# A change to a kernel

A Trainium2 kernel in raw Bass. Each change is traced through the code before it is run; then its result is given, and at the end why.

## The inputs

From the reference program:

~~~python
D_MODEL = 1024
BATCH = 1
SEQ = 1024
DEPTH = 1
D_FF = 2816
GLA_HEADS = 4
GLA_DK = D_MODEL // 2
GLA_DV = D_MODEL
GLA_HK = GLA_DK // GLA_HEADS
GLA_HV = GLA_DV // GLA_HEADS
GLA_GATE_RANK = 16
GLA_GATE_NORMALIZER = 16.0
GLA_CHUNK = 64
CONV_DIM = D_MODEL
CONV_WIDTH = 31
SPLIT_SIZES = (GLA_DK, GLA_DK, GLA_DV, GLA_GATE_RANK, GLA_DV, 2 * CONV_DIM, 2 * D_MODEL)
SPLIT_POINTS = tuple(int(s) for s in np.cumsum(SPLIT_SIZES)[:-1])
MIX_IN_WIDTH = int(sum(SPLIT_SIZES))
EPS = 1e-6
kernel_name = "hybrid_gla_conformer_conv_macaron"
_drawn_inputs = setup_inputs
def setup_inputs(seed: int = 0) -> dict:
    key = jax.random.key(seed)
    ks = jax.random.split(key, 24)
    f32 = jnp.float32
    L = DEPTH
    def nrm(k, shape, scale):
        return jax.random.normal(k, shape, f32) * scale
    def gain(k, shape):
        return 1.0 + 0.05 * jax.random.normal(k, shape, f32)
    return {
        "x": jax.random.normal(ks[0], (BATCH, SEQ, D_MODEL), f32),
        "ffn1_pre_g": gain(ks[1], (L, D_MODEL)),
        "ffn1_w_in": nrm(ks[2], (L, D_MODEL, 2 * D_FF), D_MODEL ** -0.5),
        "ffn1_w_out": nrm(ks[3], (L, D_FF, D_MODEL), D_FF ** -0.5),
        "ffn1_post_g": gain(ks[4], (L, D_MODEL)),
        "mix_pre_g": gain(ks[5], (L, D_MODEL)),
        "w_mix_in": nrm(ks[6], (L, D_MODEL, MIX_IN_WIDTH), D_MODEL ** -0.5),
        "gla_w_gate_up": nrm(ks[7], (L, GLA_GATE_RANK, GLA_DK), GLA_GATE_RANK ** -0.5),
        "gla_b_gate": nrm(ks[8], (L, GLA_DK), 0.1),
        "gla_norm_g": gain(ks[9], (L, GLA_HV)),
        "gla_w_proj": nrm(ks[10], (L, GLA_DV, D_MODEL), GLA_DV ** -0.5),
        "conv_dw_w": nrm(ks[11], (L, CONV_WIDTH, CONV_DIM), CONV_WIDTH ** -0.5),
        "conv_dw_b": nrm(ks[12], (L, CONV_DIM), 0.02),
        "conv_ln_g": gain(ks[13], (L, CONV_DIM)),
        "conv_ln_b": nrm(ks[14], (L, CONV_DIM), 0.02),
        "conv_w_proj": nrm(ks[15], (L, CONV_DIM, D_MODEL), CONV_DIM ** -0.5),
        "w_mix_out": nrm(ks[16], (L, D_MODEL, D_MODEL), D_MODEL ** -0.5),
        "mix_post_g": gain(ks[17], (L, D_MODEL)),
        "ffn2_pre_g": gain(ks[18], (L, D_MODEL)),
        "ffn2_w_in": nrm(ks[19], (L, D_MODEL, 2 * D_FF), D_MODEL ** -0.5),
        "ffn2_w_out": nrm(ks[20], (L, D_FF, D_MODEL), D_FF ** -0.5),
        "ffn2_post_g": gain(ks[21], (L, D_MODEL)),
    }
def setup_inputs(seed=0):
    import zlib
    import numpy as np
    out = dict(_drawn_inputs(seed))
    spreads = {}
    factors = {'conv_dw_b': 2.878, 'conv_ln_b': 5.617, 'ffn2_post_g': 3.473}
    for name, (base, spread) in spreads.items():
        noise = np.random.default_rng([zlib.crc32(name.encode()), seed]).standard_normal(out[name].shape)
        drawn = base * np.exp(spread * noise) if base else spread * noise
        out[name] = __import__('jax').numpy.asarray(drawn.astype(out[name].dtype))
    for name, factor in factors.items():
        out[name] = (out[name] * factor).astype(out[name].dtype)
    return out
~~~

## The kernel

This version passes the check below. Parts that the changes do not touch are left out, as marked.

~~~python
import concourse.bass as bass
from concourse import mybir
from contextlib import ExitStack
D, SEQ, DFF = 1024, 1024, 2816
HEADS, DK, DV, RANK = 4, 128, 256, 16
TAPS = 31
EPS = 1e-6
P = 128
KT = D // P
TT = SEQ // P
HALF = SEQ // 2
FPAIRS = DFF // P // 2
C_Q, C_K, C_V = 0, HEADS * DK, 2 * HEADS * DK
C_LR = C_V + HEADS * DV
# ... lines 15 to 24 left out
S_GP = S_HEAD + 8 * HEADS
# ... lines 26 to 33 left out
U_HEAD = U_LR2
U_GP = U_HEAD + 16 * HEADS
U_CP = U_GP + 8
# ... lines 37 to 41 left out
G_LN = G_HEAD + 16 * HEADS
# ... lines 43 to 53 left out
J_OG0, J_OG1, J_QK, J_V, J_CA, J_CB, J_G0, J_G1 = range(8)
# ... lines 55 to 58 left out
def build(nc, x, ffn1_pre_g, ffn1_w_in, ffn1_w_out, ffn1_post_g, mix_pre_g, w_mix_in, gla_w_gate_up,
          gla_b_gate, gla_norm_g, gla_w_proj, conv_dw_w, conv_dw_b, conv_ln_g, conv_ln_b, conv_w_proj,
          w_mix_out, mix_post_g, ffn2_pre_g, ffn2_w_in, ffn2_w_out, ffn2_post_g, ident_c, masks_c, out):
    F32, FR, U8 = mybir.dt.float32, mybir.dt.float32r, mybir.dt.uint8
# ... lines 63 to 74 left out
    x1_d = scratch("x1_d", (P, TT, D))
    x2_d = scratch("x2_d", (P, TT, D))
    gate_d = scratch("gate_d", (2, KT, P, SEQ))
    ot_d = scratch("ot_d", (KT, P, SEQ))
    c_d = scratch("c_d", (KT, P, SEQ))
    m_d = scratch("m_d", (KT, P, SEQ))
    with ctx:
        BASE = -(-nc.sbuf_base // 32) * 32
        def at(name, kb, shape, dt=F32):
            return nc.alloc_sbuf_tensor_at(name, shape, dt, offset=BASE + int(kb * 1024))
        XH = at("XH", 0, [P, KT, SEQ], FR)
        XL = at("XL", 32, [P, KT, SEQ], FR)
# ... lines 87 to 89 left out
        FACC = at("FACC", 112, [P, TT * D])
        H = at("H", 144, [P, 2, 2, SEQ], FR)
        vec_rows = at("vec_rows", 184, [P, P])
        cw_rows = at("cw_rows", 185, [P, 2, P])
        mask_rows = at("mask_rows", 186, [P, 8, P])
        o_raw = at("o_raw", 160, [P, 2, D])
        o_h = at("o_h", 168, [P, 2, D], FR)
        o_l = at("o_l", 176, [P, 2, D], FR)
        xt = at("xt", 184, [P, 2, D])
        junk_s = [at("junk_s1", 196, [P, D]), at("junk_s2", 200, [P, D])]
        junk_w = [at("junk_w1", 160, [P, D]), at("junk_w2", 164, [P, D])]
        gB = at("gB", 192, [P, D])
        sgt = at("sgt", 196, [P, 2, 512])
        hf = at("hf", 200, [P, 2, 512])
        glrT = at("glrT", 112, [RANK, SEQ])
        b_sb = at("b_sb", 116, [P, SEQ])
        q_sb = at("q_sb", 120, [P, SEQ])
        k_sb = at("k_sb", 124, [P, SEQ])
        R = at("R", 128, [P, 3, SEQ])
        ON = at("ON", 128, [P, TT, DV])
        qb = at("qb", 140, [P, SEQ])
        kdT = at("kdT", 144, [P, SEQ])
        v_sb = at("v_sb", 148, [P, TT, DV])
        og = at("og", 156, [P, 2, SEQ])
        S_sb = at("S_sb", 164, [P, TT, DV])
        A_sb = at("A_sb", 172, [P, TT, P])
        ub = at("ub", 176, [P, 2, SEQ + TAPS - 1])
        acc = at("acc", 184.5, [P, 2, SEQ])
        tmp = at("tmp", 192.5, [P, 2, 2, 512])
        wgu = at("wgu", 200.5, [RANK, P])
        junk_o = at("junk_o", 202.5, [P, DV])
        CB = at("CB", 144, [P, KT, SEQ])
        OTF = at("OTF", 112, [P, KT - 2, SEQ])
        sq = at("sq", 176, [P, 2, SEQ])
        gt = at("gt", 184, [P, 2, 2, 512])
        mt = at("mt", 192, [P, 2, 2, 512])
        vr = at("vr", 200, [P, 2, 512])
        ident = at("ident", 204, [P, P])
        masks = at("masks", 204.5, [P, 8, P], U8)
        cw = at("cw", 205.5, [P, 8 * TAPS])
        cols = at("cols", 206.5, [P, 64])
        el = at("el", 206.75, [P, TT])
        st = at("st", 206.8125, [P, 32])
        half_c = at("half_c", 206.9375, [P, 8])
        one_c = at("one_c", 207, [P, 1])
        ones_m = at("ones_m", 207.0625, [P, P])
        PU = nc.alloc_psum_tensor("PU", [P, 2, 2, 512], F32)
        PG = nc.alloc_psum_tensor("PG", [P, 2, 1024], F32)
        def sem(name):
            return ctx.enter_context(nc.semaphore(name))
        raw_full = [sem("raw_full0"), sem("raw_full1")]
        w_hi, w_lo = sem("w_hi"), sem("w_lo")
        o_full = [sem("o_full0"), sem("o_full1")]
        o_hi, o_lo = sem("o_hi"), sem("o_lo")
        unit_done = sem("unit_done")
        unit_free = [sem("unit_free0"), sem("unit_free1")]
        g_done = sem("g_done")
        g_free = [sem("g_free0"), sem("g_free1")]
        sg_ready, h_hi, h_lo = sem("sg_ready"), sem("h_hi"), sem("h_lo")
        ident_in, mask_in, const_set, rows_in, rows_zero, cols_ps, cols_ready = [sem(n) for n in (
            "ident_in", "mask_in", "const_set", "rows_in", "rows_zero", "cols_ps", "cols_ready")]
        x_in = [sem(f"x_in{t}") for t in range(TT)]
        x_full = [sem("x_full0"), sem("x_full1")]
        gb_full, sq1, rs1, post_a, x_new = [sem(n) for n in ("gb_full", "sq1", "rs1", "post_a", "x_new")]
        x_stored = [sem(f"x_stored{t}") for t in range(TT)]
        sq2, rs2, xn_ready, xt_hi, pow_in = [sem(n) for n in ("sq2", "rs2", "xn_ready", "xt_hi", "pow_in")]
        wgu_full, lg_act, la_done, b_done, d_ready, e_ready, t_ready = [sem(n) for n in (
            "wgu_full", "lg_act", "la_done", "b_done", "d_ready", "e_ready", "t_ready")]
        qb_exp, qb_ready, el_ready, state_step, gla_zero = [sem(n) for n in (
            "qb_exp", "qb_ready", "el_ready", "state_step", "gla_zero")]
        o_sq, o_rs, pool_mul, conv_step, conv_free, ot_stored = [sem(n) for n in (
            "o_sq", "o_rs", "pool_mul", "conv_step", "conv_free", "ot_stored")]
        gate_stored = [sem("gate_stored0"), sem("gate_stored1")]
# ... lines 163 to 170 stand in the diff
        out_stored = sem("out_stored")
        block = ctx.enter_context(nc.Block())
        @block.sync
        def _(sp):
            def raw(s, par, parts):
                if isinstance(s, int):
                    if s >= 2:
# ... lines 178 to 195 left out
            def norm(q0, src, dst, done):
                for a in range(2):
                    sp.dma_start(xt[:, a, :], src[:, a, :]).then_inc(x_full[a], 16)
                for t in range(TT):
                    sp.wait_ge(x_new, q0 + t + 1)
                    sp.dma_start(dst[:, t, :], FACC[:, t * D:(t + 1) * D]).then_inc(done[t], 16)
                    if t + 2 < TT:
# ... lines 203 to 207 left out
            sp.dma_start(ident[:, :], ident_c).then_inc(ident_in, 16)
# ... lines 209 to 218 left out
            sp.dma_start(cw_rows[0:8 * TAPS - P, 1, :], cwv[P:8 * TAPS, :]).then_inc(rows_in, 16)
            load_x(range(4, TT))
# ... lines 221 to 235 left out
            def head(h, first):
# ... lines 237 to 240 left out
                one_block(s + J_OG1, par[J_OG1], wmv, C_OG + h * DV + P)
                if first:
                    two_blocks(s + J_QK, par[J_QK], wmv, C_Q + h * DK, wmv, C_K + h * DK)
                if first:
                    sp.wait_ge(unit_done, U_LR2)
# ... lines 246 to 248 left out
                if not first:
                    two_blocks(s + J_QK, par[J_QK], wmv, C_Q + h * DK, wmv, C_K + h * DK)
# ... lines 251 to 262 left out
            def store_c(h):
                for a in range(2):
                    sp.wait_ge(conv_free, 2 + 2 * h + a + 1)
                    sp.dma_start(c_d[ds(2 * h + a, 1), :, :].rearrange("a p t -> p a t"),
                                 acc[:, a:a + 1, :]).then_inc(c_stored[a], 16)
            head(0, True)
            with sp.Fori(1, HEADS) as h:
# ... lines 270 to 273 left out
            sp.wait_ge(ot_stored, 16 * (HEADS - 1))
            for k in range(KT - 2):
                sp.dma_start(OTF[:, k, :], ot_d[k, :, :]).then_inc(ot_full, 16)
            for a in range(2):
                sp.wait_ge(c_stored[a], 16 * (HEADS - 1))
            for k in range(KT - 2):
                sp.dma_start(CB[:, CPLACE[k], :], c_d[k, :, :]).then_inc(c_early, 16)
            store_c(HEADS - 1)
            for a in range(2):
                sp.wait_ge(c_stored[a], 16 * HEADS)
                sp.wait_ge(gate_stored[a], 32 * HEADS)
            def gates(n, which):
                f, half = n // 2 * 2, n % 2
                sp.dma_start(gt[:, n % 2, :, :],
# ... lines 288 to 294 stand in the diff
                    sp.wait_ge(ot_lo, KT + 2)
                    for k in (KT - 2, KT - 1):
                        sp.dma_start(CB[:, CPLACE[k], :], c_d[k, :, :]).then_inc(c_late, 16)
                if n in (1, 3):
                    s = S_GP + 2 + n // 2
                    wide(s, s % 2, wgv, (s - S_GP) * 2 * P)
                if n == 5:
                    wide(S_CP, S_CP % 2, wcv, 0)
            for i in range(4):
                for half in range(2):
                    n = 2 * i + half
                    if n < 2:
                        sp.wait_ge(unit_free[n], U_GP // 2 + 4)
                    else:
                        sp.wait_ge(mm_t, n - 1)
                    gates(n, 1)
                    sp.wait_ge(m_stored[half], 64)
                    sp.dma_start(mt[:, half, :, :],
# ... lines 313 to 332 left out
            for t in range(TT):
                sp.wait_ge(x_stored[t], 32)
            norm(16, x2_d, outv, [out_stored] * TT)
            sp.wait_ge(out_stored, 16 * TT)
        @block.tensor
        def _(pe):
# ... lines 339 to 346 left out
            def unit(u, p, s, par, half, nblk, ready=None, ks=range(KT), between=None):
                pe.wait_ge(w_lo, s + 1)
                pe.wait_ge(unit_free[p], u)
                tok = slice(half * HALF, (half + 1) * HALF)
                for b in range(nblk):
# ... lines 352 to 354 left out
                    last = dense(PU[:, p, b, :], lambda k: w_h[:, par, k, col], lambda k: w_l[:, par, k, col],
                                 lambda k: XH[:, k, tok], lambda k: XL[:, k, tok], ks, None if b else ready)
                last.then_inc(unit_done, 1)
            def v_unit(u, idx, s, par, half):
                pe.wait_ge(w_lo, s + 1)
                pe.wait_ge(unit_free[idx % 2], u)
                for j in range(4):
                    tok = slice((4 * half + j) * P, (4 * half + j + 1) * P)
                    last = dense(PU[:, idx % 2, j // 2, (j % 2) * DV:(j % 2 + 1) * DV],
                                 lambda k: XH[:, k, tok], lambda k: XL[:, k, tok],
                                 lambda k: w_h[:, par, k, :], lambda k: w_l[:, par, k, :])
                last.then_inc(unit_done, 1)
# ... lines 367 to 386 left out
            def transposes(banks, free, done, n, p0, half, fps):
                if fps[0] == 0:
                    pe.wait_ge(xn_ready, p0 + 4 * half + 4)
                for fp in fps:
                    pe.wait_ge(free[fp % 2], n // 2 + fp // 2)
                    for fi in range(2):
                        f = 2 * fp + fi
                        for j in range(4):
                            c = (4 * half + j) * D + f * P
                            last = pe.transpose(banks(fp % 2, fi)[:, j * P:(j + 1) * P], FACC[:, c:c + P], ident[:, :])
                    last.then_inc(done, 1)
            def u_transposes(u, p0, half, fps=range(4)):
                transposes(lambda p, b: PU[:, p, b, :], unit_free, unit_done, u, p0, half, fps)
# ... lines 400 to 403 left out
            def ffn(s0, u0, g0, hu0, o0, p0, next_first):
# ... lines 405 to 421 left out
                ab(0, filled(unit_free, u0 - 4))
# ... lines 423 to 444 left out
            pe.transpose(PG[:, 0, 0:P], vec_rows[:, :], ident[:, :])
            for i in range(2):
                last = pe.transpose(PG[:, 0, 512 + i * P:512 + (i + 1) * P], cw_rows[:, i, :], ident[:, :])
# ... lines 448 to 452 left out
            def head(h, first):
# ... lines 454 to 458 left out
                def level(lv, m):
                    g_wait(lv % 2, gf + 1 + lv // 2)
                    pe.wait_ge(t_ready, 8 * h + m + 1)
                    for c in range(TT):
# ... lines 463 to 467 left out
                if first:
# ... lines 469 to 471 left out
                    unit(U_LR2 // 2, 0, S_LR, S_LR % 2, 1, 1, filled(unit_free, U_N1B))
                    unit(U_LR2 // 2, 1, S_HEAD, S_HEAD % 2, 1, 1)
                    pe.wait_ge(unit_free[0], U_LR2 // 2 + 1)
# ... lines 475 to 480 left out
                for j in (J_OG0, J_OG1):
# ... lines 482 to 484 left out
                for half in range(2):
                    hu(J_QK, half)
# ... lines 487 to 490 left out
                for c in range(TT):
                    tok = slice(c * P, (c + 1) * P)
                    last = pe.transpose(PG[:, 1, tok], R[:, 0, tok], ident[:, :])
# ... lines 494 to 504 left out
                for c in range(TT):
# ... lines 506 to 510 left out
                for half in range(2):
                    pe.wait_ge(unit_free[half], u0 + J_V + 1)
                for half in range(2):
                    g_wait(half, gf + 5)
                    for c in range(4 * half, min(4 * half + 4, TT - 1)):
# ... lines 516 to 532 left out
                for dvt in range(2):
                    for c in range(TT):
                        last = pe.transpose(PG[:, dvt, c * P:(c + 1) * P], ON[:, c, dvt * P:(dvt + 1) * P], ident[:, :])
# ... lines 536 to 540 left out
            with pe.Fori(1, HEADS) as h:
                head(h, False)
            def gp(e, half, between=None):
                ready = {n: (ot_lo, KT * half + n + 1) for n in range(KT)} if e == 0 else None
                unit(U_GP // 2 + e, half, S_GP + e, (S_GP + e) % 2, half, 2, ready, GP_KS, between)
            def mean():
                pe.wait_ge(c_sum, KT - 1)
                for half in range(2):
                    g_wait(half, G_LN // 2)
                    pe.matmul(PG[:, half, 0:512], ones_m[:, :], vr[:, half, :], start=True, stop=True).then_inc(g_done, 1)
            def variance():
                pe.wait_ge(sq_sum, KT - 1)
                g_wait(0, G_LN // 2 + 1)
                for c in range(TT):
                    last = pe.matmul(PG[:, 0, c:c + 1], vr[:, c // 4, (c % 4) * P:(c % 4 + 1) * P], ones_m[:, 0:1],
                                     start=True, stop=True)
                last.then_inc(g_done, 1)
            def rows():
                pe.wait_ge(diag_ready, 1)
                g_wait(1, G_LN // 2 + 1)
                for half in range(2):
                    last = pe.matmul(PG[:, 1, half * 512:(half + 1) * 512], ones_m[:, :], vr[:, half, :],
                                     start=True, stop=True)
                last.then_inc(g_done, 1)
# ... lines 565 to 575 stand in the diff
                    ready = {n: (ct_lo, 8 * half + n + 1) for n in range(KT)} if i == 0 else None
                    unit(U_CP // 2 + i, half, S_CP + i, (S_CP + i) % 2, half, 2, ready, CT_KS)
                hu = HU_CP + 2 * i
                out_half(0, G_CP // 2 + 8 * i, O_CP + 2 * i, hu + 1, hu + 1, i == 0)
                out_half(1, G_CP // 2 + 8 * i + 4, O_CP + 2 * i, hu + 2, hu + 2, False)
            u_transposes(U_N2A, 16, 0)
            ffn(S_FFN2, U_FFN2, G_FFN2, HU_FFN2, O_FFN2, 16, False)
        @block.scalar
        def _(act):
            A = act.activation
            def hi(par, full, used, nblk=2):
                act.wait_ge(raw_full[par], full)
                if used is not None:
                    act.wait_ge(unit_done, used)
                A(w_h[:, par, :, 0:nblk * P], w_raw[:, par, :, 0:nblk * P], ACT.Copy).then_inc(w_hi, 1)
            def full(s, turns):
                return 32 * (s // 2 + 1) + 32 * turns
            def ohi(i, a, o0, g):
# ... lines 594 to 596 left out
                A(o_h[:, a, :], o_raw[:, a, :], ACT.Copy).then_inc(o_hi, 1)
            def facc(t):
                return FACC[:, t * D:(t + 1) * D]
            def square1(t, q0, g, junk):
# ... lines 601 to 605 left out
                A(junk[0][:, :], facc(t), ACT.Square, accum_out=st[:, t % 4:t % 4 + 1]).then_inc(sq1, 1)
            def square2(t, p0, junk):
# ... lines 608 to 613 left out
                A(junk[1][:, :], facc(t), ACT.Square, accum_out=st[:, 12 + t % 4:13 + t % 4]).then_inc(sq2, 1)
            def scale(t, p0):
                if p0:
                    act.wait_ge(x_stored[t], 2 * p0)
                act.wait_ge(rs2, p0 + t + 1)
                A(facc(t), facc(t), ACT.Copy, scale=st[:, 20 + t % 4:21 + t % 4]).then_inc(xn_ready, 1)
            def fill(banks, done, n, gain, half):
                for fp in range(4):
                    act.wait_ge(done, n + fp + 1)
                    for fi in range(2):
                        f = 2 * fp + fi
                        A(XH[:, f, half * HALF:(half + 1) * HALF], banks(fp % 2, fi), ACT.Copy,
                          scale=cols[:, gain + f:gain + f + 1]).then_inc(xt_hi, 1)
            def u_fill(u, gain, half):
                fill(lambda p, b: PU[:, p, b, :], unit_done, u, gain, half)
            def g_fill(g, gain, half):
                fill(lambda p, b: PG[:, p, b * 512:(b + 1) * 512], g_done, g, gain, half)
            def evacuate(i, idx, u0):
                p, a, half = idx % 2, idx % 2, idx // 2
                act.wait_ge(unit_done, u0 + 4 * i + idx + 1)
                act.wait_ge(unit_free[p], u0 // 2 + 2 * i + idx // 2)
                A(sgt[:, p, :], PU[:, p, 0, :], ACT.Silu).then_inc(sg_ready, 1)
                act.wait_ge(unit_free[p], u0 // 2 + 2 * i + idx // 2 + 1)
                A(H[:, a, 0, half * HALF:(half + 1) * HALF], hf[:, p, :], ACT.Copy).then_inc(h_hi, 1)
            def ffn(s0, u0, g0, o0, gain, last_turn):
                def ahead(i, a, nblk=2):
                    s = s0 + 2 + a
                    hi(s % 2, full(s, i), u0 + 4 * i + 3 + a, nblk)
                def step(i, after_a0=None):
# ... lines 643 to 649 left out
                    ahead(i, 0)
                    evacuate(i, 3, u0)
                    ahead(i, 1)
# ... lines 653 to 660 left out
                last_turn(i, lambda a, nblk: ahead(i, a, nblk), g0 // 2 + 2 + 8 * i)
            square2(0, 0, junk_s)
            for t in range(1, 4):
                square2(t, 0, junk_s)
                scale(t - 1, 0)
            scale(3, 0)
# ... lines 667 to 670 left out
            for t in range(4, 8):
                square2(t, 0, junk_s)
                if t > 4:
                    scale(t - 1, 0)
            scale(7, 0)
            def ffn1_last(i, ahead, g):
                def s1(t):
# ... lines 678 to 692 stand in the diff
                act.wait_ge(unit_done, U_HEAD + 16 * h + 2 * j + half + 1)
                if k == 0:
                    act.wait_ge(pool_mul, 8 * h + 7 + half)
                else:
                    act.wait_ge(gate_stored[half], 32 * h + 16)
                A(tmp[:, half, :, :], PU[:, half, :, :], ACT.Sigmoid).then_inc(unit_free[half], 1)
                act.wait_ge(unit_free[half], U_HEAD // 2 + 8 * h + j + 1)
                act.dma_start(gate_d[:, ds(2 * h + k, 1), :, half * HALF:(half + 1) * HALF]
                              .rearrange("a f p t -> p (a f) t"), tmp[:, half, :, :]).then_inc(gate_stored[half], 16)
            def head(h, first):
                u0 = U_HEAD + 16 * h
                g0 = G_HEAD + 16 * h
                def ahead(j, nblk=2):
                    s = S_HEAD + j + 1
                    used = u0 + 2 * j
                    if first and j == J_OG0:
                        used = U_LR2 + 1
                    hi(s % 2, full(s, 4 * h), used, nblk)
                def to_tmp(j, half, turn, gated):
                    act.wait_ge(unit_done, head_unit(h, j, half) + 1)
                    if turn < 2:
                        act.wait_ge(gate_stored[half], 32 * h)
                    else:
                        act.wait_ge(pool_mul, 8 * h + turn - 1)
                    A(tmp[:, half, 0, :], PU[:, half, gated, :], ACT.Sigmoid)
                    A(tmp[:, half, 1, :], PU[:, half, 0, :], ACT.Copy).then_inc(unit_free[half], 1)
                def exps(first, last):
                    for m in range(first, last):
                        act.wait_ge(d_ready, 8 * h + m + 1)
# ... lines 722 to 727 stand in the diff
                    act.wait_ge(unit_done, U_LR2 + 1)
                    A(glrT[:, HALF:SEQ], PU[0:RANK, 0, 0, :], ACT.Copy).then_inc(unit_free[0], 1)
                else:
                    to_gate(h - 1, 1, 1)
                ahead(J_OG0, 1)
                if first:
                    to_tmp(J_OG0, 1, 1, 0)
                A(st[:, 28:29], cols[:, ds(V_BG + h, 1)], ACT.Copy).then_inc(lg_act, 1)
                act.wait_ge(lg_act, 4 * h + 1)
                act.wait_ge(g_done, g0 + H_LG + 1)
                A(R[:, 0, :], PG[:, 0, :], ACT.Abs, bias=st[:, 28:29]).then_inc(lg_act, 1)
                act.wait_ge(lg_act, 4 * h + 2)
                A(R[:, 0, :], R[:, 0, :], ACT.Exp, scale=-1.0).then_inc(lg_act, 1)
                act.wait_ge(lg_act, 4 * h + 3)
                A(R[:, 0, :], R[:, 0, :], ACT.Ln, bias=1.0).then_inc(lg_act, 1)
# ... lines 743 to 745 left out
                ahead(J_OG1)
                for half in range(2):
                    to_tmp(J_OG1, half, 2 + half, 0)
                ahead(J_QK)
                for half in range(2):
                    tok = slice(half * HALF, (half + 1) * HALF)
                    act.wait_ge(unit_done, u0 + 2 * J_QK + half + 1)
                    A(q_sb[:, tok], PU[:, half, 0, :], ACT.Copy, scale=DK ** -0.5)
                    A(k_sb[:, tok], PU[:, half, 1, :], ACT.Copy).then_inc(unit_free[half], 1)
                exps(0, 3)
                A(qb[:, :], b_sb[:, :], ACT.Exp, scale=1.0 / 16).then_inc(qb_exp, 1)
                A(el[:, :], b_sb[:, P - 1:SEQ:P], ACT.Exp, scale=1.0 / 16).then_inc(el_ready, 1)
                ahead(J_V)
                for half in range(2):
                    act.wait_ge(unit_done, u0 + 2 * J_V + half + 1)
                    A(v_sb[:, 4 * half:4 * half + 4, :], PU[:, half, :, :].rearrange("p a (b n) -> p (a b) n", b=2),
                      ACT.Copy).then_inc(unit_free[half], 1)
                act.wait_ge(g_done, g0 + H_KT + 1)
                A(kdT[:, :], PG[:, 1, :], ACT.Copy).then_inc(g_free[1], 1)
                exps(3, 6)
                ahead(J_CA)
# ... lines 767 to 769 left out
                ahead(J_CB)
                for half in range(2):
                    to_tmp(J_CB, half, 6 + half, 1)
                for half in range(2):
                    act.wait_ge(g_done, g0 + H_O + half + 1)
                    for c in range(4):
                        act.wait_ge(o_sq, 8 * h + 4 * half + c)
                        A(junk_o[:, :], PG[:, half, c * DV:(c + 1) * DV], ACT.Square,
                          accum_out=st[:, 4 * half + c:4 * half + c + 1]).then_inc(o_sq, 1)
                    act.wait_ge(o_rs, 2 * h + half + 1)
                    for c in range(4):
                        last = A(ON[:, 4 * half + c, :], PG[:, half, c * DV:(c + 1) * DV], ACT.Copy,
                                 scale=st[:, 20 + 4 * half + c:21 + 4 * half + c])
                    last.then_inc(g_free[half], 1)
                ahead(J_G0)
                for k, half in ((0, 0), (0, 1), (1, 0)):
                    to_gate(h, k, half)
                    if (k, half) == (0, 1):
                        ahead(J_G1)
            head(0, True)
            with act.Fori(1, HEADS) as h:
                head(h, False)
            for half in range(2):
                act.wait_ge(unit_done, U_GP - 1 + half)
                for k in GP_KS:
                    if k >= KT - 2:
                        act.wait_ge(g_free[k % 2], G_LN // 2)
                        src = og[:, k % 2, half * HALF:(half + 1) * HALF]
                    else:
                        act.wait_ge(ot_full, 16 * (KT - 2))
                        src = OTF[:, k, half * HALF:(half + 1) * HALF]
                    A(XH[:, k, half * HALF:(half + 1) * HALF], src, ACT.Copy).then_inc(xt_hi, 1)
                if half == 0:
                    to_gate(HEADS - 1, 1, 1)
            def gp_ahead(e):
# ... lines 805 to 817 stand in the diff
                else:
                    for p in range(2):
                        act.wait_ge(g_free[p], G_LN // 2 + 1)
                if k == 0:
                    A(vr[:, :, :].rearrange("p a n -> p (a n)"), CB[:, CPLACE[0], :], ACT.Square).then_inc(sq_ready, 1)
                    continue
                if k >= 3:
                    act.wait_ge(sq_sum, k - 2)
                A(sq[:, k % 2, :], CB[:, CPLACE[k], :], ACT.Square).then_inc(sq_ready, 1)
            for half in range(2):
                store_m(1, half)
            gp_ahead(2)
            store_m(2, 0)
            for k in range(KT):
                if k < KT - 1:
                    act.wait_ge(scaled, k + 1)
# ... lines 834 to 836 left out
                A(c, c, ACT.Silu, scale=cols[:, V_LG + k:V_LG + k + 1],
                  bias=cols[:, V_LB + k:V_LB + k + 1]).then_inc(c_act, 1)
            store_m(2, 1)
            gp_ahead(3)
            for half in range(2):
                act.wait_ge(unit_done, U_CP - 1 + half)
                for k in CT_KS:
                    act.wait_ge(c_act, k + 1)
                    A(XH[:, k, half * HALF:(half + 1) * HALF], CB[:, CPLACE[k], half * HALF:(half + 1) * HALF],
                      ACT.Copy).then_inc(xt_hi, 1)
                store_m(3, half)
            for i in range(4):
# ... lines 849 to 854 left out
                for half in range(2):
                    act.wait_ge(mm_t, 2 * i + half + 1)
                    A(H[:, :, 0, half * HALF:(half + 1) * HALF], hf[:, :, :], ACT.Copy).then_inc(h_hi, 1)
            hi((S_FFN2 + 1) % 2, full(S_FFN2 + 1, 0), U_CP + 8)
            def s1(t):
                square1(t, 8, G_CP // 2 + 24 + 4 * (t // 4), junk_s)
            def s2(t):
                square2(t, 16, junk_s)
            def sc(t):
                scale(t, 16)
            s1(0), s1(1), s2(0), s1(2), s2(1), s1(3), s2(2), s1(4), s2(3)
            sc(0), s1(5), sc(1), s2(4), sc(2), s1(6), sc(3), s2(5), s1(7)
            u_fill(U_N2A, V_FFN2, 0)
            s2(6), sc(4), s2(7), sc(5), sc(6), sc(7)
            def ffn2_last(i, ahead, g):
# ... lines 870 to 877 left out
        def _(dve):
            TT_, STT, TS = dve.tensor_tensor, dve.scalar_tensor_tensor, dve.tensor_scalar
            def post(t, q0, factor, gbs):
# ... lines 881 to 883 left out
                STT(f, f, st[:, 4 + t % 4:5 + t % 4], gB[:, :], ALU.mult, ALU.mult).then_inc(post_a, 1)
                dve.wait_ge(post_a, q0 + t + 1)
                dve.wait_ge(x_full[t % 2], 16 * (q0 // 2 + t // 2 + 1))
                STT(f, f, factor, xt[:, t % 2, :], ALU.mult, ALU.add).then_inc(x_new, 1)
            def fill(banks, free, gain, half, hi0):
                for fp in range(4):
                    for fi in range(2):
                        f = 2 * fp + fi
                        dve.wait_ge(xt_hi, hi0 + 8 * half + f + 1)
                        last = STT(XL[:, f, half * HALF:(half + 1) * HALF], banks(fp % 2, fi),
                                   cols[:, gain + f:gain + f + 1], XH[:, f, half * HALF:(half + 1) * HALF],
                                   ALU.mult, ALU.subtract)
                    last.then_inc(free[fp % 2], 1)
            def u_fill(gain, half, hi0):
                fill(lambda p, b: PU[:, p, b, :], unit_free, gain, half, hi0)
            def g_fill(gain, half, hi0):
                fill(lambda p, b: PG[:, p, b * 512:(b + 1) * 512], g_free, gain, half, hi0)
            def add_out(t, g, first=False):
                for n in range(2):
# ... lines 903 to 905 left out
                    op = dve.tensor_copy(f, src) if first else TT_(f, src, f, ALU.add)
                    op.then_inc(g_free[t % 2], 1)
            def hidden(i, idx, u0, hu0):
# ... lines 909 to 911 left out
                TT_(hf[:, p, :], PU[:, p, 1, :], sgt[:, p, :], ALU.mult).then_inc(unit_free[p], 1)
                dve.wait_ge(h_hi, hu0 + 4 * i + idx + 1)
                tok = slice(half * HALF, (half + 1) * HALF)
                TT_(H[:, a, 1, tok], hf[:, p, :], H[:, a, 0, tok], ALU.subtract).then_inc(h_lo, 1)
# ... lines 916 to 936 left out
            dve.tensor_copy(cols[:, 0:VROWS], PG[:, 0, 0:VROWS]).then_inc(cols_ready, 1)
            dve.tensor_copy(cw[:, :], PG[:, 0, 512:512 + 8 * TAPS]).then_inc(cols_ready, 1)
# ... lines 939 to 941 left out
            dve.tensor_copy(masks[:, :, :], mask_rows[:, :, :]).then_inc(cols_ready, 1)
# ... lines 943 to 956 left out
            for a in range(2):
                dve.memset(ub[:, a, 0:TAPS - 1], 0.0).then_inc(conv_free, 1)
# ... lines 959 to 961 left out
            with dve.Fori(0, HEADS) as h:
# ... lines 963 to 965 left out
                def minus(m):
                    r = R[:, m % 3, :]
                    if m == 0:
                        TT_(r.rearrange("p (c n) -> p c n", n=P), bc[:, :, P - 1:P].to_broadcast([P, TT, P]), bc,
# ... lines 970 to 974 left out
                    mid = bv[:, :, 0, n - 1:n].to_broadcast([P, SEQ // (2 * n), n])
                    TT_(rv[:, :, 1, :], bv[:, :, 1, :], mid, ALU.subtract)
                    TT_(rv[:, :, 0, :], mid, bv[:, :, 0, :], ALU.subtract).then_inc(d_ready, 1)
                def times(m):
                    dve.wait_ge(e_ready, 8 * h + m + 1)
                    r = R[:, m % 3, :]
                    if m == 0:
                        TT_(r, r, k_sb[:, :], ALU.mult).then_inc(t_ready, 1)
# ... lines 983 to 985 left out
                    TT_(rv[:, :, 1, :], rv[:, :, 1, :], qv[:, :, 1, :], ALU.mult)
                    TT_(rv[:, :, 0, :], rv[:, :, 0, :], kv[:, :, 0, :], ALU.mult).then_inc(t_ready, 1)
                def select(lv):
# ... lines 989 to 993 left out
                    if lv == 7:
                        dve.copy_predicated(A_sb[:, :, :], masks[:, lv:lv + 1, :].to_broadcast([P, TT, P]),
# ... lines 996 to 999 left out
                    dve.copy_predicated(
                        A_sb[:, :, :].rearrange(right, a=2, n=n)[:, :, :, 1, :],
                        masks[:, lv:lv + 1, :].rearrange(right, a=2, n=n)[:, :, :, 1, :].to_broadcast([P, TT, P // (2 * n), n]),
                        PG[:, lv % 2, 0:SEQ // 2].rearrange("p (c s n) -> p c s n", c=TT, n=n)).then_inc(g_free[lv % 2], 1)
                dve.wait_ge(g_done, g0 + H_LG + 1)
                dve.wait_ge(lg_act, 4 * h + 2)
                TS(R[:, 1, :], PG[:, 0, :], cols[:, ds(V_BG + h, 1)], 0.0, ALU.add, ALU.min).then_inc(g_free[0], 1)
                dve.wait_ge(g_free[0], gf + 1)
                dve.wait_ge(lg_act, 4 * h + 4)
                TT_(R[:, 1, :], R[:, 1, :], R[:, 0, :], ALU.subtract).then_inc(la_done, 1)
                dve.wait_ge(la_done, h + 1)
                for c in range(TT):
                    tok = slice(c * P, (c + 1) * P)
                    last = dve.tensor_tensor_scan(b_sb[:, tok], one_c[:, 0:1].to_broadcast([P, P]), R[:, 1, tok], 0.0,
                                                  ALU.mult, ALU.add)
# ... lines 1015 to 1018 left out
                for half in range(2):
                    dve.wait_ge(unit_free[half], un + J_QK + 1)
# ... lines 1021 to 1023 left out
                TT_(qb[:, :], qb[:, :], q_sb[:, :], ALU.mult).then_inc(qb_ready, 1)
# ... lines 1025 to 1044 left out
                for c in range(TT - 1):
# ... lines 1046 to 1049 left out
                    elif c:
                        dve.wait_ge(state_step, 5 * h + n)
                    op = STT(S_sb[:, c + 1, :], S_sb[:, c, :], el[:, c:c + 1], PG[:, c // 4, (c % 4) * DV:(c % 4 + 1) * DV],
                             ALU.mult, ALU.add)
# ... lines 1054 to 1058 left out
                def conv(a):
                    dve.wait_ge(pool_mul, 8 * h + 6 + 2 * a)
                    dve.wait_ge(c_stored[a], 16 * h)
                    per = 2 * TAPS - 1
                    for w in range(TAPS):
                        for half in range(2):
                            n = 2 * w + half
                            o = acc[:, a, half * HALF:(half + 1) * HALF]
                            src = ub[:, a, half * HALF + w:half * HALF + w + HALF]
                            tap = cw[:, ds(8 * w + a + 2 * h, 1)]
                            if w == 0:
                                op = TS(o, src, tap, cols[:, ds(V_CB + a + 2 * h, 1)], ALU.mult, ALU.add)
                            else:
                                dve.wait_ge(conv_step, per * (2 * h + a) + n - 1)
                                op = STT(o, src, tap, o, ALU.mult, ALU.add)
                            op.then_inc(conv_step if n < per else conv_free, 1)
                conv(0)
                for d in range(2):
                    dve.wait_ge(g_done, g0 + H_OT + d + 1)
                    dve.wait_ge(pool_mul, 8 * h + 4)
                    STT(og[:, d, :], PG[:, d, :], cols[:, V_GN + d:V_GN + d + 1], og[:, d, :], ALU.mult, ALU.mult)\
# ... lines 1080 to 1089 stand in the diff
                return CB[:, CPLACE[k], :]
            gated(0, 0)
            gated(0, 1)
            for k in (KT - 2, KT - 1):
                dve.wait_ge(c_late, 32)
                dve.wait_ge(c_sum, k - 1)
                TT_(vrf, vrf, c_tile(k), ALU.add).then_inc(c_sum, 1)
            gated(1, 0)
            def square_sum(k):
                dve.wait_ge(sq_ready, k + 1)
                if k > 1:
                    dve.wait_ge(sq_sum, k - 1)
                TT_(vrf, vrf, sq[:, k % 2, :], ALU.add).then_inc(sq_sum, 1)
            dve.wait_ge(g_done, G_LN + 2)
            for k in range(KT):
                if k < KT - 1:
                    v = c_tile(k).rearrange("p (a n) -> p a n", a=2)
                    TT_(v, v, PG[:, :, 0:512], ALU.subtract).then_inc(centred, 1)
                else:
                    for half in range(2):
                        v = CB[:, CPLACE[k], half * HALF:(half + 1) * HALF]
                        TT_(v, v, PG[:, half, 0:512], ALU.subtract).then_inc(g_free[half], 1)
# ... lines 1112 to 1117 left out
            TS(st[:, 0:TT], PG[:, 0, 0:TT], EPS, None, ALU.add).then_inc(g_free[0], 1)
            dve.wait_ge(rs_ready, 1)
            for c in range(TT):
                last = TS(vr[:, c // 4, (c % 4) * P:(c % 4 + 1) * P], ident[:, :], st[:, 8 + c:9 + c], float(D),
                          ALU.mult, ALU.mult)
            last.then_inc(diag_ready, 1)
            gated(2, 1)
            dve.wait_ge(g_done, G_LN + 4)
            for k in range(KT):
                TT_(c_tile(k), c_tile(k), PG[:, 1, :], ALU.mult).then_inc(scaled if k < KT - 1 else g_free[1], 1)
            gated(3, 0)
            for half in range(2):
                for n, k in enumerate(CT_KS):
                    tok = slice(half * HALF, (half + 1) * HALF)
                    dve.wait_ge(xt_hi, 48 + 8 * half + n + 1)
                    TT_(XL[:, k, tok], CB[:, CPLACE[k], tok], XH[:, k, tok], ALU.subtract).then_inc(ct_lo, 1)
# ... lines 1134 to 1137 left out
            for i in range(4):
                for half in range(2):
                    n = 2 * i + half
                    dve.wait_ge(unit_done, U_CP + n + 1)
                    dve.wait_ge(gt_full[half], 64 + 16 * (i + 1))
                    TT_(gt[:, half, :, :], PU[:, half, :, :], gt[:, half, :, :], ALU.mult).then_inc(unit_free[half], 1)
                    dve.wait_ge(unit_free[half], U_CP // 2 + i + 1)
                    dve.wait_ge(mt_full[half], 16 * (i + 1))
                    TT_(hf[:, :, :], gt[:, half, :, :], mt[:, half, :, :], ALU.add).then_inc(mm_t, 1)
# ... lines 1147 to 1150 left out
                    TT_(H[:, :, 1, tok], hf[:, :, :], H[:, :, 0, tok], ALU.subtract).then_inc(h_lo, 1)
                for t in range(1, TT):
# ... lines 1153 to 1168 left out
        def _(pool):
# ... lines 1170 to 1177 left out
            def rstd(src, dst, n, scale, pows, done):
                pool.nop(nofuse=True)
                PS(src, src, scale, EPS, ALU.mult, ALU.add).then_inc(pow_in, 1)
                pool.wait_ge(pow_in, pows)
                PT(dst, src, half_c[:, 0:n], ALU.pow).then_inc(done, 1)
            def rs(kind, t, q0, pows):
                j = t % 4
                if kind == 1:
# ... lines 1186 to 1188 left out
                    rstd(st[:, j:j + 1], st[:, 4 + j:5 + j], 1, 1.0 / D, pows, rs1)
                else:
                    pool.wait_ge(sq2, q0 + t + 1)
                    rstd(st[:, 12 + j:13 + j], st[:, 20 + j:21 + j], 1, 1.0 / D, pows, rs2)
# ... lines 1193 to 1202 left out
            pool.memset(half_c[:, :], -0.5).then_inc(const_set, 1)
            pool.memset(one_c[:, :], 1.0).then_inc(const_set, 1)
            pool.memset(ones_m[:, :], 1.0 / D).then_inc(const_set, 1)
# ... lines 1206 to 1221 left out
            staggered(0, 8, range(4), 8)
            lo(S_LR, S_LR % 2, 1)
            lo(S_HEAD, S_HEAD % 2, 1)
            staggered(0, 8, range(4, 8), 16)
            with pool.Fori(0, HEADS) as h:
                s0 = S_HEAD + 8 * h
                un = U_HEAD // 2 + 8 * h
# ... lines 1229 to 1234 stand in the diff
                    for half in range(2):
# ... lines 1236 to 1242 stand in the diff
                    pool.wait_ge(conv_free, 2 * h + a + 1)
                    for half in range(2):
                        pool.wait_ge(unit_free[half], un + j + 1)
                        PT(ub[:, a, TAPS - 1 + half * HALF:TAPS - 1 + (half + 1) * HALF], tmp[:, half, 0, :],
                           tmp[:, half, 1, :], ALU.mult).then_inc(pool_mul, 1)
                    if a == 0:
                        ahead(J_CB)
                for half in range(2):
                    pool.wait_ge(o_sq, 8 * h + 4 * half + 4)
                    rstd(st[:, 4 * half:4 * half + 4], st[:, 20 + 4 * half:24 + 4 * half], 4, 1.0 / DV,
                         24 + 2 * h + half + 1, o_rs)
                ahead(J_G0)
                ahead(J_G1)
            for half in range(2):
                tok = slice(half * HALF, (half + 1) * HALF)
                for n, k in enumerate(GP_KS):
                    pool.wait_ge(xt_hi, 32 + 8 * half + n + 1)
                    src = og[:, k % 2, tok] if k >= KT - 2 else OTF[:, k, tok]
                    PT(XL[:, k, tok], src, XH[:, k, tok], ALU.subtract).then_inc(ot_lo, 1)
            lo(S_GP + 1, (S_GP + 1) % 2)
            vrf = vr[:, :, :].rearrange("p a n -> p (a n)")
            pool.wait_ge(gate_stored[1], 32 * HEADS)
            pool.wait_ge(c_early, 16 * (KT - 2))
            for k in range(1, KT - 2):
                if k > 1:
                    pool.wait_ge(c_sum, k - 1)
                PT(vrf, CB[:, CPLACE[0], :] if k == 1 else vrf, CB[:, CPLACE[k], :], ALU.add).then_inc(c_sum, 1)
            lo(S_GP + 2, (S_GP + 2) % 2)
            pool.wait_ge(g_free[0], G_LN // 2 + 2)
            PT(st[:, 8:8 + TT], st[:, 0:TT], half_c[:, :], ALU.pow).then_inc(rs_ready, 1)
            lo(S_GP + 3, (S_GP + 3) % 2)
            lo(S_CP, S_CP % 2)
# ... lines 1275 to 1286 left out
def kernel(**inputs):
# ... lines 1288 to 1293 left out
    masks = np.stack(levels + [i == j], axis=1).astype(np.float32)
    arrays = {f"in_{n}": np.ascontiguousarray(inputs[n]) for n in INPUTS}
    arrays["c_ident"] = np.eye(P, dtype=np.float32)
    arrays["c_masks"] = np.ascontiguousarray(masks)
    args = [nc.dram_tensor(n, a.shape, mybir.dt.from_np(a.dtype), kind="ExternalInput").ap() for n, a in arrays.items()]
    out = nc.dram_tensor("out_dram", (1, SEQ, D), mybir.dt.float32, kind="ExternalOutput").ap()
# ... lines 1300 to 1302 left out
~~~

## The check

Each version is built for the chip and then run in the instruction-level simulator with its race detector on. The run must end, and the outputs must be finite and agree with the reference within bounds. A version can fail by a data race, a semaphore race, a deadlock, NaN or inf, wrong values, a read of memory that it has not written, or a refusal by the build. The simulator fills memory that was never written with NaN and refuses most reads of bytes that still belong to an earlier tile.

## Change 1, to the kernel above

~~~diff
--- before.py
+++ after.py
@@ -163,8 +163,8 @@
         c_stored = [sem("c_stored0"), sem("c_stored1")]
         ot_full, ot_lo, ct_lo, c_early, c_late, c_sum = [sem(n) for n in (
             "ot_full", "ot_lo", "ct_lo", "c_early", "c_late", "c_sum")]
-        centred, sq_ready, sq_sum, rs_ready, diag_ready, scaled, c_act, mm_t = [sem(n) for n in (
-            "centred", "sq_ready", "sq_sum", "rs_ready", "diag_ready", "scaled", "c_act", "mm_t")]
+        m_ready, centred, sq_ready, sq_sum, rs_ready, diag_ready, scaled, c_act, mm_t = [sem(n) for n in (
+            "m_ready", "centred", "sq_ready", "sq_sum", "rs_ready", "diag_ready", "scaled", "c_act", "mm_t")]
         gt_full = [sem("gt_full0"), sem("gt_full1")]
         mt_full = [sem("mt_full0"), sem("mt_full1")]
         m_stored = [sem("m_stored0"), sem("m_stored1")]
@@ -288,7 +288,9 @@
                              gate_d[which, f:f + 2, :, half * HALF:(half + 1) * HALF].rearrange("a p t -> p a t"))\
                     .then_inc(gt_full[n % 2], 16)
             for n in range(8):
-                if n >= 2:
+                if 2 <= n < 4:
+                    sp.wait_ge(m_ready, n - 1)
+                elif n >= 4:
                     sp.wait_ge(unit_free[n % 2], U_GP // 2 + n // 2)
                 gates(n, 0)
                 if n == 1:
@@ -565,11 +567,12 @@
             gp(0, 0)
             gp(0, 1)
             gp(1, 0)
-            gp(1, 1, mean)
+            gp(1, 1)
+            mean()
             gp(2, 0)
-            gp(2, 1, variance)
-            rows()
-            gp(3, 0)
+            gp(2, 1)
+            variance()
+            gp(3, 0, rows)
             gp(3, 1)
             for i in range(4):
                 for half in range(2):
@@ -678,15 +681,13 @@
                     square1(t, 0, g + 6 * (t // 4), junk_w)
                 def s2(t):
                     square2(t, 8, junk_w)
-                s1(0), s1(1), s2(0), s1(2), s2(1), s1(3), s2(2), s2(3)
-                for t in range(4):
-                    scale(t, 8)
+                s1(0), s1(1), s2(0), s1(2), s2(1), s1(3), s2(2), scale(0, 8), scale(1, 8), s2(3), scale(2, 8), scale(3, 8)
                 evacuate(i, 2, U_FFN1)
                 ahead(0, 1)
                 g_fill(G_N1A, V_MIX, 0)
                 evacuate(i, 3, U_FFN1)
                 ahead(1, 1)
-                s1(4), s1(5), s2(4), s1(6), s2(5), scale(4, 8), s1(7), s2(6), scale(5, 8), s2(7), scale(6, 8), scale(7, 8)
+                s1(4), s1(5), s2(4), s1(6), s2(5), scale(4, 8), s1(7), s2(6), scale(5, 8), scale(6, 8), s2(7)
             ffn(S_FFN1, U_FFN1, G_FFN1, O_FFN1, V_FFN1, ffn1_last)
             def to_gate(h, k, half):
                 j = J_G0 + k
@@ -722,6 +723,7 @@
                         A(R[:, m % 3, :], R[:, m % 3, :], ACT.Exp, scale=1.0 / 16).then_inc(e_ready, 1)
                 if first:
                     to_tmp(J_OG0, 0, 0, 0)
+                    scale(7, 8)
                     act.wait_ge(unit_done, U_X + 2)
                     A(glrT[:, 0:HALF], PU[0:RANK, 1, 0, :], ACT.Copy).then_inc(unit_free[1], 1)
                     u_fill(U_N1B, V_MIX, 1)
@@ -805,13 +807,21 @@
                 s = S_GP + e + 1
                 hi(s % 2, full(s, 0), U_GP + 2 * e)
             def store_m(e, half):
-                act.wait_ge(unit_free[half], U_GP // 2 + e + 1)
+                if e == 0:
+                    act.wait_ge(m_ready, half + 1)
+                else:
+                    act.wait_ge(unit_free[half], U_GP // 2 + e + 1)
                 act.dma_start(m_d[2 * e:2 * e + 2, :, half * HALF:(half + 1) * HALF].rearrange("a p t -> p a t"),
                               mt[:, half, :, :]).then_inc(m_stored[half], 16)
             gp_ahead(0)
+            for half in range(2):
+                act.wait_ge(unit_done, U_GP + half + 1)
+                for b in range(2):
+                    act.wait_ge(gate_stored[b], 32 * HEADS)
+                A(mt[:, half, :, :], PU[:, half, :, :], ACT.Copy).then_inc(unit_free[half], 1)
+            gp_ahead(1)
             store_m(0, 0)
             store_m(0, 1)
-            gp_ahead(1)
             for k in range(KT):
                 if k < KT - 1:
                     act.wait_ge(centred, k + 1)
@@ -1080,10 +1090,14 @@
                         .then_inc(g_free[d], 1)
                 conv(1)
             def gated(e, half):
+                dve.wait_ge(gt_full[half], 16 * (e + 1))
+                if e == 0:
+                    m = mt[:, half, :, :]
+                    dve.wait_ge(unit_free[half], U_GP // 2 + 1)
+                    TT_(m, m, gt[:, half, :, :], ALU.mult).then_inc(m_ready, 1)
+                    return
                 dve.wait_ge(unit_done, U_GP + 2 * e + half + 1)
-                dve.wait_ge(gt_full[half], 16 * (e + 1))
-                if e:
-                    dve.wait_ge(m_stored[half], 16 * e)
+                dve.wait_ge(m_stored[half], 16 * e)
                 TT_(mt[:, half, :, :], PU[:, half, :, :], gt[:, half, :, :], ALU.mult).then_inc(unit_free[half], 1)
             vrf = vr[:, :, :].rearrange("p a n -> p (a n)")
             def c_tile(k):
@@ -1229,6 +1243,7 @@
                 def ahead(j, nblk=2):
                     lo(s0 + j + 1, (S_HEAD + j + 1) % 2, nblk)
                 ahead(J_OG0, 1)
+                ahead(J_OG1)
                 for half in range(2):
                     pool.wait_ge(ot_stored, 16 * h)
                 for d, j in ((0, J_OG0), (1, J_OG1)):
@@ -1236,7 +1251,7 @@
                         pool.wait_ge(unit_free[half], un + j + 1)
                         PT(og[:, d, half * HALF:(half + 1) * HALF], tmp[:, half, 0, :], tmp[:, half, 1, :], ALU.mult)\
                             .then_inc(pool_mul, 1)
-                    ahead(j + 1)
+                ahead(J_QK)
                 ahead(J_V)
                 ahead(J_CA)
                 for a, j in ((0, J_CA), (1, J_CB)):
~~~

### Trace

1. The hunks in order.
 - Semaphore `m_ready` is added.
 - SP: gate loads n = 2, 3 into `gt` wait `m_ready` instead of `unit_free`.
 - PE: `mean` and `variance` move after their units, and `rows` moves inside `gp(3, 0)`. They use PG and `vr`.
 - ACT, `ffn1_last`: `scale` and `s2` are reordered over FACC and `st`, and `scale(7, 8)` moves into `head`, after `to_tmp(J_OG0, 0, 0, 0)`.
 - ACT, mixer: for e = 0 it copies PU[:, half] into `mt[:, half]`, `store_m(0)` waits `m_ready`, and `gp_ahead(1)` moves earlier.
 - DVE: `gated(0, half)` multiplies `mt` in place by `gt` and increments `m_ready`.
 - Pool: `ahead(J_OG1)` moves before the `og` products, and `ahead(J_QK)` follows both.

2. SP gates. n=2 overwrites gt[0] and waits `m_ready` 1, which `gated(0,0)` raises after reading gt[0]. n=3 waits 2, raised by `gated(0,1)`. n=4 waits `unit_free[0]` U_GP//2+2. The ACT copy gives +1 and `gated(1,0)` gives +2 after reading gt[0]. Only DVE increments `m_ready`, in order. These counts hold.

3. PE order. `mean` waits `c_sum` 7: Pool gives 5 (k=1..5) and DVE gives 2 (k=6,7) before `gated(1,0)`. Nothing in `gp(1,1)` needs the mean. `gp(2,1)` needs `unit_free[1]` +2 from `gated(1,1)`, whose place is left out; the old unit took the same wait. `gp(3,0)` needs w_lo S_GP+4. Pool reaches `lo(S_GP + 3)` after `g_free[0]` G_LN//2+2, which follows `variance`, already issued on PE. The matching hi is `gp_ahead(2)`, which stands before any `scaled` wait. The place of `gated(2,0)` is also left out. No cycle appears in the printed lines.

4. `ffn1_last`. `scale(0,8)` waits rs2 ≥ 9 and `scale(1,8)` waits 10, with s2(0), s2(1) and s1(3) already issued. `scale(6,8)` waits 15 with s2(6) and s1(7) issued. Pool's `staggered` body is left out, but nothing printed makes rs2 of tile 6 depend on s2(7).

5. Could `scale(7, 8)` after `to_tmp(J_OG0, 0, 0, 0)` deadlock? The second-half transposes wait xn_ready 16. ACT's own order takes the OG0 unit and U_X+2 before `u_fill(U_N1B...)`, which suggests PE issues that unit before those transposes; the PE lines are left out. Its weights need `lo(S_HEAD...)`, which Pool runs before `staggered(0, 8, range(4, 8), 16)`. Its writes, tmp half 0 at 192.5 to 196.5 KB, cover part of gB (192 to 196). gB is last read by the tile 7 `post`. s2(7) reads the result of that `post` and still stands before `to_tmp`, though its wait is among the left-out lines. No fault shows.

6. Pool. `ahead(J_OG1)` is the lo of the QK slot. Its hi on ACT is `ahead(J_OG1)`, placed before `to_tmp(J_OG1, ...)`, which is the first ACT wait on this head's `pool_mul` (8h+1). So hi does not need the delayed `og` products. For h=1 and h=3 the order is the same, and `to_tmp(J_OG0)` waits `gate_stored` 32h, not `pool_mul`. `ahead(J_QK)` keeps its place after the OG1 products. No cycle.

7. New ACT writer of `mt`. `mt` is at 192 KB, [P,2,2,512] fp32 = 8 KB: half 0 covers 192 to 196, half 1 covers 196 to 200. Who else owns these bytes?
 - `tmp` is 192.5 to 200.5. Its last readers are the gate DMAs, and the copy waits `gate_stored[b]` 128 on both, so this is covered. Pool's products from tmp precede through the `pool_mul` waits in `to_gate`.
 - `acc` is at 184.5 KB, [P,2,SEQ] fp32 = 8 KB, and ends at 192.5. acc[:,1] is 188.5 to 192.5, so its last 512 bytes per partition (tokens 896 to 1023) are the first 512 bytes of mt half 0, block 0.

8. What ordered `acc` before `mt` in the old code? DVE itself wrote mt in `gated(0,0)`, after its own `conv(1)`. It also waited `gt_full[0]` 16. SP issues gates(0) only after `store_c(HEADS - 1)` and `sp.wait_ge(c_stored[a], 16 * HEADS)`, so both the conv writes and the DMA read of acc were finished.

9. What orders the new copy? Its waits are `unit_done` U_GP+1 and `gate_stored` 128. Trace each back.
 - U_GP+1 is gp(0,0): it needs `ot_lo` 1..8, w_lo and unit_free[0].
 - `ot_lo` comes from Pool, which waits `xt_hi`.
 - `xt_hi` comes from ACT's XH fills, which wait unit_done U_GP-1, `ot_full` 96 and `g_free[k % 2]` G_LN//2.
 - `ot_full` loads are issued by SP before `store_c(HEADS - 1)`. They follow `ot_stored` 48, which concerns earlier heads.
 - `g_free[d]` of the last head comes from the STT into `og[:, d, :]`. DVE issues that STT before the last `conv(1)`.
 - gp_ahead(0) waits raw_full of slot S_GP+1 and unit_done U_GP. That slot's load line is left out, but the loads from n=1 on are S_GP+2 and later, and no load of it stands between `store_c(HEADS - 1)` and that loop.
 - `gate_stored` 128 follows ACT's own Sigmoid copies and DMAs, and waits on no conv.
 Nothing reaches conv_free or c_stored of the last head's a=1.

10. By hand for h=3, a=1. conv(1) runs 62 operations of 512 elements, and every odd n writes acc[:,1,512:1024], including tokens 896 to 1023. By the Trainium skill's VectorE page, an fp32 two-tensor operation runs at 1x, (512+151)/0.96, about 690 ns, so conv(1) lasts roughly 40 µs. ACT's copy needs, among other things, 16 short XH fills at most, the Pool subtractions and one PE unit after `g_free[1]`, so it can land within that span. Even if it came later, SP's DMA from `acc[:, 1:2, :]` into c_d is not ordered with it either: ACT waits no `c_stored` before the copy.

11. Does the wait in `gated(0,0)` on gt_full[0] help? It orders only the in-place multiply, after the ACT write has happened. The overlap is real on both sides: conv's accumulation may pick up PU values, and mt may pick up conv values. Both are finite.

12. The rest of the hunk. `store_m(0, half)` waits m_ready half+1, after the multiply. `gated(1, half)` waits `m_stored[half]` 16 before overwriting mt. `gp_ahead(1)` waits unit_done U_GP+2, which the half 1 copy already waited for. ACT reads PU and writes SBUF in fp32, which is legal. PU half p is next written after `unit_free[p]` +1, which the copy raises. These stand.

13. Weighing. The semaphore counts and the moved blocks show no cycle. One fault stands: ACT's write of mt half 0 at 192 to 192.5 KB is unordered with the last head's conv writes to acc[:,1] and with the c_d store that reads it. The missing order is on every schedule, and a race detector should report it before any value comparison. Wrong values would follow otherwise. The forecast is a data race.

Verdict before the run: it fails with a data race (chance of passing: 4 in 100).

### Result

The version read memory that it had not written, or went out of bounds.

~~~text
RuntimeError: Attempt to read data for sbuf tensor acc_83 (id: 40) accessed memory that's potentially conflicting with
  - mt_91 (line 84, 
~~~

## Trying a fix

Steps 7 to 10 found this fault: the message's `acc_83` is `acc` and its conflicting `mt_91` is `mt`. The message is cut after line 84, so the reader is unnamed. ACT needs completed `c_stored` DMAs before its copy; waiting in DVE's `gated` would be too late.

~~~diff
--- before.py
+++ after.py
@@ -819,4 +819,5 @@
                 for b in range(2):
                     act.wait_ge(gate_stored[b], 32 * HEADS)
+                    act.wait_ge(c_stored[b], 16 * HEADS)
                 A(mt[:, half, :, :], PU[:, half, :, :], ACT.Copy).then_inc(unit_free[half], 1)
             gp_ahead(1)
~~~

Each last store follows its convolution's `conv_free`, so count 64 on both `c_stored` semaphores puts the final writes and reads of `acc` before the copy. It is the final count, and nothing leading to those stores waits for this copy, so no cycle appears. The stop came late in the run, which speaks for the earlier moves. The hidden risk is the moved PE calls and the left-out places of `gated(1, 1)` and `gated(2, 0)`. Chance of passing: 86 in 100.

The patched version passed the check.

The run confirms that waiting for both `c_stored` counts before the copy satisfies the check. It does not test a wait on `c_stored[1]` alone, nor was it run on a chip. The patch cures the fault. It orders slightly more than needed, since `mt` half 0 meets only `acc[:, 1]`. It gives up overlap of the early copy with the last `conv(1)` and its store; the rest of the change stays.

## Why change 1 failed

The deciding rule is the check's own: most reads of bytes that have since passed to another tile are refused. Before the change, DVE's wait on `gt_full`, which SP raises only after the full `c_stored` counts, kept the first `mt` write behind every use of `acc`.

A chip would be harmed too: the Trainium skill's architecture page calls unsynchronised concurrent access to the same memory by independent engines a real hazard.

The trace in hindsight. Steps 7 to 10 reached the cause, and their arithmetic holds.

One phrase in step 9 is too wide: `gate_stored` 128 does follow earlier convs, because `to_gate` waits `pool_mul` and Pool's last `ub` products wait `conv_free` 8, the end of head 2's `conv(1)`. It follows no last-head `conv(1)`, so the conclusion stands.

The step that missed the result is 13: "a race detector should report it before any value comparison". It assumed that the race detector is the first to object. The check's text also states that the simulator "refuses most reads of bytes that still belong to an earlier tile". Step 10 already had the copy able to land within `conv(1)`, while `STT(o, src, tap, o, ALU.mult, ALU.add)` keeps reading `acc`, and SP's DMA reads it afterwards. With two names over one address range, such a read meets the ownership rule.

Step 11 went on to mixed finite values and did not ask whether the simulator would allow the read at all. The trace named no second fault, and the patched version showed none.

To carry over. When a change gives an overlapping buffer a new, earlier first writer, compare the byte ranges and trace that writer's waits back to the last use of the old buffer. If the old name can still be read after the write, weigh the simulator's refusal of that read as well as a race report.
